# A change to a kernel

A Trainium2 kernel in raw Bass. Each change is traced through the code before it is run; then its result is given, and at the end why.

## The inputs

From the reference program:

~~~python
D_MODEL = 2048
BATCH = 1
SEQ = 512
DEPTH = 2
CHUNK = 64
HEAD_DIM = 64
D_MIX = D_MODEL
A_HEADS = (D_MIX // 2) // HEAD_DIM
A_WIDTH = A_HEADS * HEAD_DIM
A_LEFT_CHUNKS = 8
A_BAND = (A_LEFT_CHUNKS + 1) * CHUNK
MAX_REL_DIST = 128
B_HEADS = (D_MIX - A_WIDTH) // HEAD_DIM
B_WIDTH = B_HEADS * HEAD_DIM
B_KV_HEADS = max(1, B_HEADS // 8)
B_KV_WIDTH = B_KV_HEADS * HEAD_DIM
B_WINDOW = 128
B_BAND_CHUNKS = max(1, B_WINDOW // CHUNK)
B_BAND = B_BAND_CHUNKS * CHUNK
ROPE_THETA = 10000.0
EPS = 1e-6
NEG = -1e30
COL_SIZES = [A_WIDTH, A_WIDTH, A_WIDTH, A_WIDTH, B_WIDTH, B_KV_WIDTH, B_KV_WIDTH, B_WIDTH]
D_IN = sum(COL_SIZES)
SPLITS = [int(v) for v in np.cumsum(COL_SIZES)[:-1]]
kernel_name = "hybrid_chunked_relbias_swa_sink_gated"
_drawn_inputs = setup_inputs
def setup_inputs(seed: int = 0) -> dict:
    key = jax.random.key(seed)
    ks = jax.random.split(key, 8)
    x = jax.random.normal(ks[0], (BATCH, SEQ, D_MODEL), jnp.float32)
    norm_g = 1.0 + 0.02 * jax.random.normal(ks[1], (DEPTH, D_MODEL), jnp.float32)
    w_in = jax.random.normal(ks[2], (DEPTH, D_MODEL, D_IN), jnp.float32) * (D_MODEL ** -0.5)
    a_rel_bias = 0.1 * jax.random.normal(ks[3], (DEPTH, A_HEADS, 2 * MAX_REL_DIST + 1), jnp.float32)
    b_sinks = 0.5 * jax.random.normal(ks[4], (DEPTH, B_HEADS), jnp.float32)
    w_out = jax.random.normal(ks[5], (DEPTH, D_MIX, D_MODEL), jnp.float32) * (D_MIX ** -0.5)
    final_norm_g = 1.0 + 0.02 * jax.random.normal(ks[6], (D_MODEL,), jnp.float32)
    return {"x": x, "norm_g": norm_g, "w_in": w_in, "a_rel_bias": a_rel_bias,
            "b_sinks": b_sinks, "w_out": w_out, "final_norm_g": final_norm_g}
def setup_inputs(seed=0):
    import zlib
    import numpy as np
    out = dict(_drawn_inputs(seed))
    spreads = {}
    factors = {'norm_g': 8.0, 'a_rel_bias': 8.0, 'b_sinks': 8.0, 'final_norm_g': 2.79}
    for name, (base, spread) in spreads.items():
        noise = np.random.default_rng([zlib.crc32(name.encode()), seed]).standard_normal(out[name].shape)
        drawn = base * np.exp(spread * noise) if base else spread * noise
        out[name] = __import__('jax').numpy.asarray(drawn.astype(out[name].dtype))
    for name, factor in factors.items():
        out[name] = (out[name] * factor).astype(out[name].dtype)
    return out
~~~

## The kernel

This version passes the check below. Parts that the changes do not touch are left out, as marked.

~~~python
from contextlib import ExitStack
import numpy as np
import concourse.bass as bass
from concourse import mybir
F32 = mybir.dt.float32
F32R = mybir.dt.float32r
ALU = mybir.AluOpType
ACT = mybir.ActivationFunctionType
P = 128
SEQ = 512
D_MODEL = 2048
DEPTH = 2
# ... lines 13 to 23 left out
KT = D_MODEL // P
QT = SEQ // P
PAIRS = A_WIDTH // P
PTS = 4
# ... lines 28 to 37 left out
V_LAYER = PAIRS + 1
# ... lines 39 to 43 left out
SUM_K = 5
# ... lines 45 to 48 left out
SUM_PLACES = 3
SUM_TURNS = tuple(len(range(p, SUM_K, SUM_PLACES)) for p in range(SUM_PLACES))
PLAIN_FIRST = (SUM_PLACES * BLOCKS, SUM_PLACES * BLOCKS + PLAIN, SUM_PLACES * BLOCKS - PLAIN)
# ... lines 52 to 61 stand in the diff
IN_TURNS = (1, 2, 2, 2, 1)
HI_AHEAD = 3
LO_AHEAD = 2
# ... lines 65 to 93 left out
def trunk(nc, xT, w, rb, sinks, gains, cos, sin, eye, flip, ext, xs, ys, out):
    with ExitStack() as ctx:
# ... lines 96 to 99 left out
        def sem(name):
            return ctx.enter_context(nc.semaphore(name))
        with nc.sbuf_tensor("strips_tables", [P, 4, SEQ], F32) as strips_tables:
            strips = strips_tables[:, 0:2, :]
            cos_sb, sin_sb = strips_tables[:, 2, :], strips_tables[:, 3, :]
        y_sum_last = sb("y_sum_last", [P, 2, 2, SEQ], F32R)
        act_hi = sb("act_hi", [P, KT, SEQ], F32R)
        act_lo = sb("act_lo", [P, KT, SEQ], F32R)
        with nc.sbuf_tensor("xy", [P, KT, SEQ], F32) as xy:
            pass
        h_sum_t = sb("h_sum_t", [P, KT, SEQ], F32R)
# ... lines 111 to 115 left out
        v_st = sb("v_st", [P, 2048], F32R)
        probs = sb("probs", [P, 2, SEQ])
        with nc.sbuf_tensor("temp", [P, 7, SEQ], F32) as temp:
            pass
        temp_r = sb("temp_r", [P, 7, SEQ], F32R)
# ... lines 121 to 143 left out
        a_v = v_st[:, 0:1024].rearrange("p (t c) -> p t c", t=QT)
        v_own = v_st[:, 0:1024].rearrange("p (g t c) -> p g t c", g=2, t=QT)
        v_shift = v_st[:, 1024:2048].rearrange("p (g t c) -> p g t c", g=2, t=QT)
# ... lines 147 to 150 left out
        pt_b = [arena[:, Q_B + part * 2 * SEQ:Q_B + (part + 1) * 2 * SEQ].rearrange("p (b c) -> p b c", b=2)
                for part in range(2)]
        k_hi2, k_lo2 = k_st[:, 0, :, :], k_st[:, 1, :, :]
        ps_proj = [bank("ps_proj0"), bank("ps_proj1")]
        ps_s2 = ctx.enter_context(nc.psum_tensor("ps_s", [P, 2, SEQ], F32))
        ps_s = [ps_s2[:, 0, :], ps_s2[:, 1, :]]
        ps_t = [bank("ps_t0"), bank("ps_t1")]
        ps_o = [bank("ps_o0"), bank("ps_o1")]
# ... lines 159 to 169 left out
        presum = sem("presum")
        in_raw = [sem(f"in_raw{i}") for i in range(len(IN_FIRST))]
        in_done = sem("in_done")
        in_wsum = sem("in_wsum")
        in_copied = sem("in_copied")
        in_summed = sem("in_summed")
# ... lines 176 to 182 stand in the diff
        y_back = sem("y_back")
        first_done = sem("first_done")
# ... lines 185 to 257 left out
        def pair_a(L, a):
            return L * (2 * PAIRS) + a
# ... lines 260 to 281 left out
        def att_a(L, a):
            return pair_a(L, a), L * V_LAYER + a, step_a(L, a)
# ... lines 284 to 329 left out
        def y_sum(part, j):
# ... lines 331 to 334 left out
            first = (2048 if i == 3 else 0) + (part * 2 + r) * SEQ
            return buf[:, first:first + SEQ]
        def sum_banks(o):
            return (ps_proj, ps_t) if o % 2 else (ps_o, ps_s)
        def left_right(b):
            return b[:, 0:SEQ // 2], b[:, SEQ // 2:SEQ]
# ... lines 341 to 359 left out
        def in_passed(eng, L, u, j):
# ... lines 361 to 363 left out
            else:
                eng.wait_ge(in_done, L * (IN_PAIRS * 7 + PTS - 1) + (u * 14 + (half * 7 + i + PTS - 14)))
        def in_banks(pair):
            x, y = (ps_proj[0], ps_proj[1]), (ps_s[1], ps_t[1])
# ... lines 368 to 385 stand in the diff
        def carry_wait(eng):
            eng.sem_inc(carried, 1)
        @block.sync
        def _(sp):
# ... lines 390 to 416 left out
            def exchange(l, o):
                for s in range(2):
# ... lines 419 to 421 left out
                    if l < LAST:
                        sp.dma_start(xs[(j - 2) * P:(j - 1) * P, :], xy[:, j - 2, :]).then_inc(x_stored, 16)
# ... lines 424 to 431 left out
            def load_out(l):
# ... lines 433 to 450 left out
                if l < LAST:
                    for j in (OUT_TILES - 2, OUT_TILES - 1):
                        sp.wait_ge(x_ready, (l + 1) * KT + j + 1)
                        sp.dma_start(xs[j * P:(j + 1) * P, :], xy[:, j, :]).then_inc(x_stored, 16)
# ... lines 455 to 466 left out
            def keep_y(L, a):
                sp.wait_ge(y_done, pair_a(L, a) + 1)
                carry_wait(sp)
                sp.dma_start(ys[bass.ds(a * P, P), :], xy[:, Y_STAGE, :]).then_inc(y_kept, 16)
            def load_chunk(n, c):
                sp.dma_start(w_raw[:, n % 2, chunk(c)], w[n][:, chunk(c)]).then_inc(w_first[n][c], 16)
            def load_x(c):
                k, n = X_FIRST[c], X_TILES[c]
                sp.dma_start(xy[:, k:k + n, :], xT[:, k:k + n, :]).then_inc(x_in[c], 16)
# ... lines 476 to 494 left out
            with sp.Fori(0, DEPTH) as L:
# ... lines 496 to 528 left out
                sp.dma_start(xy[:, 0:PAIRS - 2, :], ys.rearrange("(t p) c -> p t c", p=P)).then_inc(y_back, 16)
# ... lines 530 to 560 left out
        def _(pe):
# ... lines 562 to 567 left out
            def project(T, s, pt, ready=None, ps=None, count=None, split=None):
                ps = ps_proj[s % 2] if ps is None else ps
                for k in range(pt * KC, (pt + 1) * KC):
                    if k % KC == 0:
                        if split is None:
                            pe.wait_ge(w_lo_done, T * PTS + (s * PTS + k // KC + 1))
                        else:
                            pe.wait_ge(w_lo_second, split)
                    if ready is not None:
                        ready(k)
                    last = k == KT - 1
                    mm = product(ps[:, :], s, k, k == 0, last)
                    if last:
                        mm.then_inc(proj_done, 1)
                if count is not None:
                    mm.then_inc(count, 1)
# ... lines 584 to 627 left out
            def scores_b(L, n):
# ... lines 629 to 631 left out
                if n == 0:
                    pe.wait_ge(k_done, L * V_LAYER + V_LAYER)
# ... lines 634 to 649 left out
            def values_b(L, n):
                kv = n // E_B // 2
                if n == 0:
                    pe.wait_ge(v_done, L * V_LAYER + V_LAYER)
# ... lines 654 to 656 left out
                for j, c, keys in blocks(n):
                    v = v_own if c % 2 or c == 0 else v_shift
                    for part in range(2):
                        mm = pe.matmul(ps_o[n % 2][:, j * 256:(j + 1) * 256], v[:, kv, c // 2, :],
                                       pt_b[part][:, n % 2, j * 256:(j + 1) * 256], start=part == 0, stop=part == 1,
                                       skip_group_check=True)
                mm.then_inc(o_done, 1)
            def attend(att, p):
                g, v, e0 = att
                if p in PV_A:
                    values_a(g, v, e0, PV_A.index(p))
                if p in TURN_A:
                    turn_a(e0, TURN_A.index(p))
                if p in SCORES_A:
                    scores_a(g, v, e0, SCORES_A.index(p))
# ... lines 672 to 678 left out
            def unit(T, att):
                for s in range(4):
                    if s > 1:
                        wait_bank(T, s)
                    for pt in range(PTS):
# ... lines 684 to 687 left out
                        project(T, s, pt)
            def sum_products_in(L, pair, i, n):
                (c1, c2), (pa, pb) = in_banks(pair)
                (c11, c12), (c21, _) = left_right(c1), left_right(c2)
                (p1, p6), (p5, p7) = left_right(pa), left_right(pb)
                h_hi = [left_right(act_hi[:, 2 * n + r, :]) for r in range(2)]
# ... lines 694 to 700 stand in the diff
                            (p7, S3, t_hi[0][1], t_lo[0][1]))
                for dst, b, hi, lo in products:
                    first = n == 0 and b in (W11, S1)
                    last = n == IN_SUM_K - 1 and dst not in (c11, c12, c21)
# ... lines 705 to 708 left out
                mm.then_inc(in_done, 1)
            def plain_products_in(pair, i, j):
                (c1, c2), _ = in_banks(pair)
                first = in_place(i).start
                for r, dst in enumerate((c1[:, :], c2[:, :])):
                    for k in range(2):
                        row = 2 * IN_SUM_K + 2 * j + k
                        cols = slice(first + (2 * r + k) * P, first + (2 * r + k + 1) * P)
                        last = j == KT // 2 - IN_SUM_K - 1 and k == 1
# ... lines 718 to 722 left out
                else:
                    mm.then_inc(in_done, 1)
            def unit_sums(T, L, u, att):
                for p in range(16):
                    attend(att, p)
                    if p == TURN_V_AT:
                        turn_v(T)
                    i = p % 8
                    kind, n = IN_CHUNKS[i]
                    q = pair_in(L, u, p)
                    if i == 0:
                        pe.wait_ge(in_summed, q * 4 + 4)
                    if i == 1:
                        pe.wait_ge(rows_added, q * 2 + (2 * L + 2))
                    pe.wait_ge(w_lo_done, T * PTS + (p + 1))
                    if kind == "s":
                        sum_products_in(L, p // 8, i, n)
                    else:
                        plain_products_in(p // 8, i, n)
# ... lines 742 to 751 left out
            def mean_square(L):
                pe.wait_ge(presum, L * 2 + 2)
# ... lines 754 to 757 left out
            def mean_square_half(h):
                sources = ((acc[1], presum, LAST * 2 + 3), (sq[0], half_sq, h * 2 + 1), (sq[1], half_sq, h * 2 + 2))
                for n, (src, ready, count) in enumerate(sources):
                    pe.wait_ge(ready, count)
# ... lines 762 to 840 left out
            for _ in range(WARM):
                pe.matmul(ps_t[0][:, 0:P], rstd[:, 0:P], rstd[:, 0:P], start=True, stop=True)
            for L in range(DEPTH):
                T = tile0(L)
                for pt in range(PTS):
                    project(T, 0, pt, ps=ps_t[0], ready=lambda k: pe.wait_ge(h_lo_done, L * KT + (k + 1)),
# ... lines 847 to 859 stand in the diff
                unit(T + A_SLOTS, att_a(L, PAIRS - 1))
                phase_b(L, T)
# ... lines 862 to 864 left out
                for pt in range(PTS):
                    for s in range(2):
# ... lines 867 to 869 left out
                        project(O, s, pt, ready=y_ready if s == 0 else None,
                                count=part_done if s == 0 and pt < PTS - 1 else None)
                for s in range(2):
                    pe.wait_ge(x_ready, L * KT + (KT + s + 1))
                    for pt in range(PTS):
                        project(O + 2, s, pt)
# ... lines 876 to 888 left out
        def _(act):
            def copy(dst, src, scale=1.0):
                return nc.scalar.activation(dst, src, ACT.Copy, scale=scale)
            def split_w(T, s, c, freed=None):
                if c == 0:
                    act.wait_ge(w_in[s % 2], T * 8 + ((s - s % 2) * 8 + 16))
                if freed is not None and c < PTS - 1:
                    act.wait_ge(freed[0], freed[1] + (c + 1))
                elif c == 0 or freed is not None:
                    act.wait_ge(proj_done, T + s)
                copy(w_hi[:, s % 2, chunk(c)], w_raw[:, s % 2, chunk(c)]).then_inc(w_hi_done, 1)
            def hi_v_a(v):
                act.wait_ge(v_turned, v + 1)
                copy(v_st[:, 0:1024].rearrange("p (t r c) -> p t r c", t=QT, c=64)[:, :, 0::3, :],
                     ps_o[0][:, :].rearrange("p (t r c) -> p t r c", t=QT, c=64)).then_inc(v_hi_done, 1)
# ... lines 904 to 966 left out
            def half_out(g, h, tile):
                act.wait_ge(o_done, g * 2 + (h + 1))
                copy(xy[64 * h:64 * h + 64, tile, :], ps_o[0][64 - 64 * h:128 - 64 * h, :]).then_inc(o_half, 1)
# ... lines 970 to 977 left out
            def attend(att, p, tile, other=lambda: None):
                g, v, e0 = att
                if p - 1 in SCORES_A:
                    normalise_a(e0, SCORES_A.index(p - 1))
                if p in TURN_A:
                    hi_p(g, e0, TURN_A.index(p))
                if p not in TURN_A:
                    other()
                if p in SCORES_A:
                    exp_a(e0, SCORES_A.index(p))
                if p in TURN_A:
                    other()
                if p in HALF_OUT_AT:
                    half_out(g, HALF_OUT_AT.index(p), tile)
# ... lines 992 to 1005 left out
            def scale_h(L, first, last):
                if first == 0:
# ... lines 1008 to 1024 stand in the diff
                    act.wait_ge(y_summed, (L * SUM_K + n + 1) * 4)
                    for j in (2 * n, 2 * n + 1):
                        copy(y_sum(0, j), xy[:, j, :]).then_inc(y_sum_hi, 1)
# ... lines 1028 to 1064 left out
            def hi_in(T, L, u, j):
                i = j % 8
                kind, n = IN_CHUNKS[i]
                if kind == "s":
                    act.wait_ge(in_wsum, (pair_in(L, u, j) * IN_SUM_K + (n + 1)) * 4)
# ... lines 1070 to 1083 left out
            def unit_sums(T, L, u, att, g, first=False, last=False):
                for p in range(16):
                    def other():
                        if last and p + HI_AHEAD >= 16:
                            hi_next(tile0(L) + A_SLOTS, L, p + HI_AHEAD - 16)
                        else:
                            hi_in(T, L, u, p + HI_AHEAD)
                    if p == HALF_OUT_AT[0]:
                        act.wait_ge(h_sum_lo, (L + 1) * (2 * IN_SUM_K))
# ... lines 1093 to 1099 stand in the diff
                    if p == TURN_V_AT:
                        hi_v_a(att[1])
                    if p % 8 == SUM_AT:
                        copy_p1(L, u, p)
                    if p == HI_Q_AT:
                        hi_q(lambda: act.wait_ge(proj_free, T + 1), g)
                    if p == HI_K_AT:
                        hi_k(lambda: act.wait_ge(proj_free, T + 2))
            def unit(T, L, att, nxt):
                hi_next(T, L, PTS - 1)
                for s in range(4):
                    for pt in range(PTS):
                        p = s * PTS + pt
                        attend(att, p, PAIRS - 1, lambda: split_w(T, s + 1, pt))
                        if p == TANH_AT:
                            gate(T - 2, t_gate)
                        if p == TURN_V_AT:
                            hi_v_a(att[1])
                        duties(T, L, p, nxt)
# ... lines 1119 to 1125 stand in the diff
                    if p == 11:
                        hi_k(lambda: act.wait_ge(rope_done, L * ROPES + 1))
                    if p == 12:
                        hi_q_b(L, 0, t_q)
            def phase_b(L, T, points, split):
                for point in points:
# ... lines 1132 to 1134 left out
                    if point == 1:
                        hi_v_b(L * V_LAYER + PAIRS)
                    if point in Q_AT:
                        for i in range(2):
                            hi_q_b(L, Q_AT.index(point) * 2 + 2 + i, t_queries(i))
# ... lines 1140 to 1152 left out
            def squares_first(js):
                for j in js:
                    if j >= 4:
                        act.wait_ge(acc_done[j % 2], j // 2 - 1)
                    nc.scalar.activation(sq_first(j), xy[:, j, :], ACT.Square).then_inc(sq_done, 1)
# ... lines 1158 to 1163 left out
            for L in range(DEPTH):
                T = tile0(L)
                load_table(1)
                for c in range(PTS):
# ... lines 1168 to 1173 left out
                    for k in range(c * KC, (c + 1) * KC):
                        if L < 1:
                            if k in X_FIRST:
                                act.wait_ge(x_in[X_FIRST.index(k)], 16)
                                act.sem_inc(x_ready, X_TILES[X_FIRST.index(k)])
                        act.wait_ge(x_ready, L * KT + (k + 1))
                        nc.scalar.activation(act_hi[:, k, :], xy[:, k, :], ACT.Copy,
# ... lines 1181 to 1187 left out
                    if L < 1:
                        squares_first((c * KC + 1, c * KC + 3))
                act.wait_ge(w_hi_second, L * PTS + PTS)
                act.sem_inc(w_hi_done, PTS)
# ... lines 1192 to 1199 stand in the diff
                        split_first(2, c, 32)
# ... lines 1201 to 1207 stand in the diff
                        if p == 2 * PTS + 2:
# ... lines 1209 to 1218 stand in the diff
                unit_sums(T + 4, L, 1, att_a(L, 0), pair_a(L, 1), first=True)
                with act.Fori(2, PAIRS - 1) as u:
                    unit_sums(T + u * 4, L, u, att_a(L, u - 1), pair_a(L, u))
                unit_sums(T + (PAIRS - 1) * 4, L, PAIRS - 1, att_a(L, PAIRS - 2), pair_a(L, PAIRS - 1), last=True)
                unit(T + A_SLOTS, L, att_a(L, PAIRS - 1), ("b", None))
                O = T + IN_TILES
                rows = (rows_done, L * ROWS_LAYER + (PTS - 1))
                parts = (part_done, L * (PTS - 1))
                def hi_y(k):
# ... lines 1228 to 1235 left out
                    copy(act_hi[:, k, :], xy[:, k, :]).then_inc(y_hi_done, 1)
# ... lines 1237 to 1239 left out
                def weights(point):
                    split_w(T + (A_SLOTS + 4), point // PTS + 1, point % PTS)
# ... lines 1242 to 1245 left out
                    if point == 55:
                        split_w(O, 1, 0, rows)
                phase_b(L, T, range(POINTS_B), weights)
                def last_weights(point):
                    if point == 56:
                        hi_ys(4, 8)
                    if 57 <= point < 60:
                        split_w(O, 1, point - 56, rows)
# ... lines 1254 to 1281 left out
            for h in range(2):
                for s in range(2):
# ... lines 1284 to 1286 left out
                    nc.scalar.activation(sq[s][:, tokens(h)], xy[:, LAST_PAIR + s, tokens(h)], ACT.Square).then_inc(half_sq, 1)
# ... lines 1288 to 1297 left out
        def _(dve):
# ... lines 1299 to 1303 left out
            def split_w(T, s, c):
                dve.wait_ge(w_hi_done, T * PTS + (s * PTS + c + 1))
                low(w_lo[:, s % 2, chunk(c)], w_raw[:, s % 2, chunk(c)],
                    w_hi[:, s % 2, chunk(c)].bitcast(F32)).then_inc(w_lo_done, 1)
# ... lines 1308 to 1381 left out
            def normalise_b(L, n):
# ... lines 1383 to 1388 left out
                for j0, nj, keys in runs(n):
# ... lines 1390 to 1393 left out
                    last = nc.vector.tensor_tensor(rows, rows, inverse, ALU.mult)
# ... lines 1395 to 1409 left out
            def sum_halves_b(L, n):
                dve.wait_ge(o_half, out_b(L, n) + 1)
                D, e = divmod(n, E_B)
                for h in range(2):
                    rows = slice(64 * h, 64 * h + 64)
                    y = xy[rows, PAIRS + 2 * D:PAIRS + 2 * D + 2, e * P:(e + 1) * P].rearrange("p r (j c) -> p r j c", j=2)
                    last = nc.vector.tensor_tensor(y, out_cols(n, rows, h), t_halves(n, rows), ALU.add)
                last.then_inc(o_sum, 1)
            def sum_halves(g, h, tile):
                dve.wait_ge(o_half, g * 2 + (h + 1))
                rows = slice(64 * h, 64 * h + 64)
                nc.vector.tensor_tensor(xy[rows, tile, :], ps_o[0][rows, :], xy[rows, tile, :], ALU.add).then_inc(o_sum, 1)
# ... lines 1422 to 1442 left out
            def attend(att, p, L, ab, tile, other=lambda: None):
                g, v, e0 = att
                if p in SCORES_A:
                    bias_a(v, L * PAIRS + ab, e0, SCORES_A.index(p))
                other()
                if p in TURN_A:
                    lo_p(e0, TURN_A.index(p))
                if p in SCORES_A:
                    invert(e0, SCORES_A.index(p))
                if p in SUM_HALVES_AT:
                    h = SUM_HALVES_AT.index(p)
# ... lines 1454 to 1463 left out
                for n in at_point(point, 0):
                    bias_b(L, n)
# ... lines 1466 to 1476 stand in the diff
                        take(T, 2, t_graw, 0.5, ps=ps_o[0])
                if kind == "b":
# ... lines 1479 to 1482 left out
                    if p == 12:
                        lo_k(L * V_LAYER + PAIRS)
                    if p == 12:
                        dve.wait_ge(k_done, L * V_LAYER + V_LAYER)
# ... lines 1487 to 1496 left out
            def sum_of_products_in(L, u, p):
                q = pair_in(L, u, p)
                done = q * 4 + 4
                (p1, p6), (p5, p7) = (left_right(b) for b in in_banks(p // 8)[1])
                (w1l, w1r), (w2l, w2r) = left_right(in_w1), left_right(in_w2)
                dve.wait_ge(in_copied, q + 1)
                nc.vector.tensor_tensor(w2r, p6, w1l, ALU.add).then_inc(in_summed, 1)
                dve.wait_ge(in_summed, done + 1)
                nc.vector.tensor_tensor(w2l, p7, w2r, ALU.add).then_inc(in_summed, 1)
                nc.vector.tensor_tensor(w1r, p5, w2r, ALU.add).then_inc(in_summed, 1)
                dve.wait_ge(in_summed, done + 3)
# ... lines 1508 to 1523 left out
            def unit_sums(T, L, u, att, ab, g, v, first=False, last=False):
                for p in range(16):
                    def other():
                        if last and p + LO_AHEAD >= 16:
                            lo_next(tile0(L) + A_SLOTS, p + LO_AHEAD - 16)
                        else:
                            lo_in(T, p + LO_AHEAD)
                    if p == 0 and not first:
                        take_pair(T - 4, L, u - 1, 1, GATES_VALUES)
                    if p == 8:
                        take_pair(T, L, u, 0, QUERIES_KEYS)
                    attend(att, p, L, ab, Y_STAGE, other)
                    if p == 0 and not first:
# ... lines 1537 to 1543 stand in the diff
                    if p == GATE_AT:
                        gate(att[0])
                    if p % 8 == SUM_AT:
                        sum_of_products_in(L, u, p)
                    if p == LO_Q_AT:
# ... lines 1549 to 1572 stand in the diff
                    lo_next(T, c)
                for s in range(4):
                    for pt in range(PTS):
                        p = s * PTS + pt
                        def other():
                            if p == 0:
                                lo_next(T, PTS - 1)
                            else:
                                split_w(T, (p - 1) // PTS + 1, (p - 1) % PTS)
# ... lines 1582 to 1591 left out
                split_w(T, 4, PTS - 1)
# ... lines 1593 to 1626 left out
            def sum_y(L, n):
                dve.wait_ge(y_lo_done, L * KT + (2 * n + 2))
                y11, y12 = left_right(xy[:, 2 * n, :])
                y21, y22 = left_right(xy[:, 2 * n + 1, :])
                done = (L * SUM_K + n) * 4
                nc.vector.tensor_tensor(y11, y12, y11, ALU.subtract).then_inc(y_summed, 1)
                dve.wait_ge(y_summed, done + 1)
                nc.vector.tensor_tensor(y12, y22, y12, ALU.subtract).then_inc(y_summed, 1)
                dve.wait_ge(y_summed, done + 2)
                nc.vector.tensor_tensor(y22, y22, y11, ALU.subtract).then_inc(y_summed, 1)
                dve.wait_ge(y_summed, done + 3)
                nc.vector.tensor_tensor(y21, y21, y22, ALU.subtract).then_inc(y_summed, 1)
            def lo_y_sums(L, n):
                for j in (2 * n, 2 * n + 1):
                    dve.wait_ge(y_sum_hi, L * (2 * SUM_K) + (j + 1))
                    low(y_sum(1, j), xy[:, j, :], y_sum(0, j).bitcast(F32)).then_inc(y_sum_lo, 1)
            def sum_w(l, o, n):
                done = (nth(l, o) * SUM_K + n) * 4
# ... lines 1645 to 1647 left out
                dve.wait_ge(w_summed, done + 1)
                nc.vector.tensor_tensor(b[S2], b[S1], b[W11], ALU.subtract).then_inc(w_summed, 1)
                nc.vector.tensor_tensor(b[S3], b[W11], b[S3], ALU.subtract).then_inc(w_summed, 1)
                dve.wait_ge(w_summed, done + 3)
                nc.vector.tensor_tensor(b[S4], b[W12], b[S2], ALU.subtract).then_inc(w_summed, 1)
# ... lines 1653 to 1655 left out
            def sum_of_products(l, o):
                (p1, p6), (p5, p7) = (left_right(b) for b in sum_banks(o)[1])
                done = nth(l, o) * 6
                dve.wait_ge(p1_copied, nth(l, o) + 1)
                nc.vector.tensor_tensor(u_sum, p6, w1[:, 0:SEQ // 2], ALU.add).then_inc(p_summed, 1)
                dve.wait_ge(p_summed, done + 1)
                nc.vector.tensor_tensor(w2[:, 0:SEQ // 2], p7, u_sum, ALU.add).then_inc(p_summed, 1)
                nc.vector.tensor_tensor(w1[:, SEQ // 2:SEQ], p5, u_sum, ALU.add).then_inc(p_summed, 1)
                dve.wait_ge(p_summed, done + 2)
                nc.vector.tensor_tensor(w2[:, SEQ // 2:SEQ], p5, w2[:, 0:SEQ // 2], ALU.add).then_inc(p_summed, 1)
                for s, rows in enumerate((w1, w2)):
                    dve.wait_ge(p_summed, done + 3 + s)
                    dve.wait_ge(res_in[s], (l * (OUT_TILES // 2) + o + 1) * 16)
                    nc.vector.tensor_tensor(rows, rows, res[s], ALU.add).then_inc(p_summed, 1)
            def add_products(l, o):
                dve.wait_ge(proj_done, tile0(l) + IN_TILES + 2 * o + 3)
                for s, rows in enumerate((w1, w2)):
                    dve.wait_ge(p_summed, nth(l, o) * 6 + 5 + s)
                    nc.vector.tensor_tensor(xy[:, 2 * o + s, :], sum_banks(o)[0][s][:, :], rows, ALU.add).then_inc(x_ready, 1)
# ... lines 1675 to 1715 left out
            def presum_squares(L):
                dve.wait_ge(acc_done[0], L * (KT // 2) + KT // 2)
                dve.wait_ge(acc_done[1], L * (KT // 2 - 1) + (KT // 2 - 1))
                nc.vector.tensor_tensor(acc[1], acc[1], acc[0], ALU.add).then_inc(presum, 1)
                dve.wait_ge(sq_done, L * KT + KT)
                dve.wait_ge(presum, L * 2 + 1)
                nc.vector.tensor_tensor(acc[1], acc[1], sq[1], ALU.add).then_inc(presum, 1)
# ... lines 1723 to 1733 left out
            def sum_odd(L, j, half, src=sq[1], count=None):
                dve.wait_ge(sq_done, L * KT + (j + 1) if count is None else count)
# ... lines 1736 to 1752 left out
            for L in range(DEPTH):
                T = tile0(L)
                for c in range(PTS):
                    if L < 1:
                        split_w(0, 0, c)
                    for k in range(c * KC, (c + 1) * KC):
# ... lines 1759 to 1762 left out
                        low(act_lo[:, k, :], xy[:, k, :], act_hi[:, k, :].bitcast(F32),
# ... lines 1764 to 1776 left out
                for pt in range(PTS - 1):
                    split_w(T, 2, pt)
                if L < 1:
                    sums_even_first((0, 2))
                split_w(T, 2, PTS - 1)
                if L < 1:
                    sums_even_first(range(4, KT, 2))
                for s in (2, 3):
                    for pt in range(PTS):
                        p = s * PTS + pt
                        if p == 2 * PTS + 1:
# ... lines 1788 to 1810 stand in the diff
                if L > 0:
                    nc.vector.memset(strips[64:P, :, SEQ - CHUNK:SEQ], NEG).then_inc(strips_set, 1)
                    dve.wait_ge(strips_set, 1)
                    dve.wait_ge(x_stored, 16 * OUT_TILES)
                    carry_wait(dve)
                unit_sums(T + 4, L, 1, att_a(L, 0), 0, pair_a(L, 1), L * V_LAYER + 1, first=True)
                with dve.Fori(2, PAIRS - 1) as u:
                    unit_sums(T + u * 4, L, u, att_a(L, u - 1), u - 1, pair_a(L, u), L * V_LAYER + u)
                u = PAIRS - 1
                unit_sums(T + u * 4, L, u, att_a(L, u - 1), u - 1, pair_a(L, u), L * V_LAYER + u, last=True)
                unit(T + A_SLOTS, L, att_a(L, PAIRS - 1), PAIRS - 1, ("b", None, None))
                O = T + IN_TILES
                def lo_ys(first, last):
                    for k in range(first, last):
                        dve.wait_ge(y_hi_done, L * KT + (k + 1))
                        low(act_lo[:, k, :], xy[:, k, :], act_hi[:, k, :].bitcast(F32)).then_inc(y_lo_done, 1)
                def weights(point):
                    split_w(T + (A_SLOTS + 4), point // PTS + 1, point % PTS)
# ... lines 1829 to 1832 left out
                    if point == 55:
                        split_w(O, 1, 0)
                def last_weights(point):
                    if point == 56:
                        lo_ys(4, 8)
                    if 57 <= point < 60:
                        split_w(O, 1, point - 56)
# ... lines 1840 to 1842 left out
                    if 60 <= point < 63:
                        split_w(O, 2, point - 60)
# ... lines 1845 to 1850 left out
                split_w(O, 2, PTS - 1)
# ... lines 1852 to 1895 left out
            nc.vector.tensor_tensor(acc[1], acc[1], acc[0], ALU.add).then_inc(presum, 1)
# ... lines 1897 to 1908 left out
        def _(pool):
            def sum_even(L, j, half, src=sq[0], count=None):
                pool.wait_ge(sq_done, L * KT + (j + 1) if count is None else count)
# ... lines 1912 to 1917 left out
            def rope(n, src, L, i):
# ... lines 1919 to 1922 left out
                nc.gpsimd.tensor_tensor(t_cos, src, cos_sb[:, :], ALU.mult).then_inc(rope_cos, 1)
                pool.wait_ge(swapped, r * 64 + 64)
# ... lines 1925 to 1936 stand in the diff
                pool.wait_ge(h_summed, done + 2)
                nc.gpsimd.tensor_tensor(y22, y22, y11, ALU.subtract).then_inc(h_summed, 1)
                pool.wait_ge(h_summed, done + 3)
                nc.gpsimd.tensor_tensor(y21, y21, y22, ALU.subtract).then_inc(h_summed, 1)
            def sum_w_in(L, u, j):
                i = j % 8
                n = IN_CHUNKS[i][1]
                done = pair_in(L, u, j) * (4 * IN_SUM_K) + n * 4
# ... lines 1945 to 1947 left out
                pool.wait_ge(in_wsum, done + 1)
                nc.gpsimd.tensor_tensor(b[S2], b[S1], b[W11], ALU.subtract).then_inc(in_wsum, 1)
                nc.gpsimd.tensor_tensor(b[S3], b[W11], b[S3], ALU.subtract).then_inc(in_wsum, 1)
                pool.wait_ge(in_wsum, done + 3)
                nc.gpsimd.tensor_tensor(b[S4], b[W12], b[S2], ALU.subtract).then_inc(in_wsum, 1)
            pool.wait_ge(ext_made, 1)
# ... lines 1954 to 1961 stand in the diff
                            sum_w_in(L, u, j)
                B = tile0(L) + A_SLOTS
# ... lines 1964 to 2034 left out
~~~

## The check

Each version is built for the chip and then run in the instruction-level simulator with its race detector on. The run must end, and the outputs must be finite and agree with the reference within bounds. A version can fail by a data race, a semaphore race, a deadlock, NaN or inf, wrong values, a read of memory that it has not written, or a refusal by the build. The simulator fills memory that was never written with NaN and refuses most reads of bytes that still belong to an earlier tile.

## Change 1, to the kernel above

~~~diff
--- before.py
+++ after.py
@@ -52,10 +52,11 @@
 W11, W12, S3, W22, S1, S2, S4 = range(7)
 IN_SUM_K = 5
 IN_CHUNKS = (("p", 0), ("s", 0), ("s", 1), ("s", 2), ("s", 3), ("s", 4), ("p", 1), ("p", 2))
-H_ORDER = (4, 0, 1, 2, 3)
-H_SUMS_AT = (10, 11, 13, 14)
-H_SUMS_AFTER = {1: 1, 3: 2, 4: 4}
-SCALE_AT = {8: (0, 5), 9: (5, 7), 10: (7, 2 * IN_SUM_K)}
+H_HI_AT = ({8: 0, 10: 1, 11: 2, 13: 3}, {8: 0, 9: 1, 10: 2, 12: 3, 14: 4})
+H_LO_AT = ({9: 0, 14: 1}, {9: 0, 10: 1, 11: 2, 13: 3, 15: 4})
+SCALE_AT = ({8: (6, 8), 9: (8, 2 * IN_SUM_K)}, {})
+SQUARES_AT = (13, 8)
+SPREAD_AT = (18, 12)
 IN_PAIRS = 2 * (PAIRS - 1)
 IN_PLACE = (0, 1, 2, 3, 4, 1, 2, 3)
 IN_FIRST = (0, PLAIN, PLAIN + BLOCKS, PLAIN + 2 * BLOCKS, PLAIN + 3 * BLOCKS)
@@ -176,7 +177,6 @@
         rows_added = sem("rows_added")
         h_scaled = sem("h_scaled")
         h_summed = sem("h_summed")
-        last_summed = sem("last_summed")
         h_sum_hi = sem("h_sum_hi")
         h_sum_lo = sem("h_sum_lo")
         y_kept = sem("y_kept")
@@ -368,18 +368,13 @@
             return (y, x) if pair else (x, y)
         def h_sum(part, j):
             n, r = divmod(j, 2)
-            at = part * 2 + r
-            if n < 2:
-                return h_sum_t[:, 8 + 4 * n + at, :]
-            if n == 4:
-                return (y_sum_last[:, 1, r, :] if part == 0 else v_st[:, 1536:2048] if r else temp_r[:, 3, :])
-            if n == 3 and part:
-                return h_sum_t[:, 7, :] if r else v_st[:, 1024:1536]
-            if n == 2:
-                return h_sum_t[:, at, :]
-            return h_sum_t[:, 4 + r, :]
-        def h_tiles():
-            return [2 * n + r for n in H_ORDER for r in range(2)]
+            if part == 0 and n == 2:
+                return y_sum_last[:, 1, r, :]
+            if part == 0 and n == 3:
+                return v_st[:, 1024 + r * SEQ:1024 + (r + 1) * SEQ]
+            if part == 0 and n == 4:
+                return h_sum_t[:, 7, :] if r else temp_r[:, 3, :]
+            return h_sum_t[:, ((10, 14), (12, 0, 2, 4, 8))[part][n] + r, :]
         in_w1, in_w2 = t_sw, t_cos
         def score_bank(e):
             return ps_o[1] if e % 2 else ps_s[0]
@@ -694,7 +689,7 @@
                 h_lo = [left_right(act_lo[:, 2 * n + r, :]) for r in range(2)]
                 t_hi = [left_right(h_sum(0, 2 * n + r)) for r in range(2)]
                 t_lo = [left_right(h_sum(1, 2 * n + r)) for r in range(2)]
-                pe.wait_ge(h_sum_lo, (L * IN_SUM_K + H_ORDER.index(n) + 1) * 2)
+                pe.wait_ge(h_sum_lo, (L * IN_SUM_K + n + 1) * 2)
                 products = ((c11, W12, h_hi[1][0], h_lo[1][0]), (c12, S4, h_hi[1][1], h_lo[1][1]),
                             (c21, W22, t_hi[1][0], t_lo[1][0]), (p1, W11, h_hi[0][0], h_lo[0][0]),
                             (p5, S1, t_hi[0][0], t_lo[0][0]), (p6, S2, t_hi[1][1], t_lo[1][1]),
@@ -847,13 +842,15 @@
                             count=first_done if pt < PTS - 1 else None)
                     project(T, 1, pt, ps=ps_o[1], split=L * PTS + (pt + 1))
                 for s in (2, 3):
-                    for pt in range(PTS):
-                        project(T, s, pt, ps=ps_o[0] if s == 2 else ps_t[1], count=in_done if s == 3 and pt < PTS - 1 else None)
-                        if s == 2 and pt == PTS - 2:
+                    def root_between(k):
+                        if (s - 2) * KT + k == SQUARES_AT[L]:
                             mean_square(L)
                             pe.wait_ge(const_in, 16 * N_CONST)
-                        if s == 2 and pt == PTS - 1:
+                        if (s - 2) * KT + k == SPREAD_AT[L]:
                             spread(L)
+                    for pt in range(PTS):
+                        project(T, s, pt, ready=root_between, ps=ps_o[0] if s == 2 else ps_t[1],
+                                count=in_done if s == 3 and pt < PTS - 1 else None)
                 with pe.Fori(1, PAIRS) as u:
                     unit_sums(T + u * 4, L, u, att_a(L, u - 1))
                 pe.wait_ge(in_summed, (L + 1) * (IN_PAIRS * 4) + 4)
@@ -1008,17 +1005,14 @@
                     act.wait_ge(h_lo_done, L * KT + KT)
                     if L > 0:
                         act.wait_ge(x_stored, 16 * OUT_TILES)
-                for k in h_tiles()[first:last]:
+                for k in range(first, last):
                     nc.scalar.activation(xy[:, k, :], xy[:, k, :], ACT.Copy,
                                          scale=gain_sb[:, L * KT + k:L * KT + k + 1]).then_inc(h_scaled, 1)
-            def hi_h_sums(L, m):
-                if m == 0:
-                    act.wait_ge(last_summed, (L + 1) * 4)
-                else:
-                    act.wait_ge(h_summed, (L * (IN_SUM_K - 1) + m) * 4)
-                if m in H_SUMS_AFTER:
-                    act.wait_ge(h_sum_lo, (L * IN_SUM_K + H_SUMS_AFTER[m]) * 2)
-                for j in h_tiles()[2 * m:2 * m + 2]:
+            def hi_h_sums(L, n):
+                act.wait_ge(h_summed, (L * IN_SUM_K + n + 1) * 4)
+                if n == IN_SUM_K - 1:
+                    act.wait_ge(h_sum_lo, (L * IN_SUM_K + n) * 2)
+                for j in (2 * n, 2 * n + 1):
                     copy(h_sum(0, j), xy[:, j, :]).then_inc(h_sum_hi, 1)
             def hi_y_sums(L, first, last):
                 for n in range(first, last):
@@ -1093,7 +1087,7 @@
                         act.wait_ge(y_kept, L * (16 * (PAIRS - 2)) + u * 16)
                         carry_wait(act)
                     attend(att, p, Y_STAGE, other)
-                    if p == 1 and first:
+                    if p == 1 and first and L < 1:
                         hi_h_sums(L, IN_SUM_K - 1)
                     if p == TANH_AT:
                         gate(T - 2, t_gate)
@@ -1119,7 +1113,7 @@
             def duties(T, L, p, nxt):
                 kind, g = nxt
                 if kind == "a_first":
-                    if p == 12:
+                    if p == 11:
                         hi_q(lambda: act.wait_ge(proj_free, T + 1), g)
                         hi_k(lambda: act.wait_ge(proj_free, T + 2))
                 if kind == "b":
@@ -1192,8 +1186,11 @@
                 if L > 0:
                     square(L, KT - 2, KT // 2 - 1, 0)
                     square(L, KT - 1, KT // 2 - 1, 1)
-                    for pt in range(PTS):
+                    scale_h(L, 0, 5)
+                    for pt in range(PTS - 1):
                         split_w(T, 2, pt, (first_done, L * (PTS - 1)))
+                    scale_h(L, 5, 2 * IN_SUM_K)
+                    split_w(T, 2, PTS - 1, (first_done, L * (PTS - 1)))
                 if L < 1:
                     for c in range(PTS - 1):
                         act.wait_ge(first_done, c + 1)
@@ -1201,7 +1198,11 @@
                     squares_first((0, 2))
                     act.wait_ge(proj_done, 2)
                     split_first(2, PTS - 1, 32)
-                    squares_first(range(4, KT, 2))
+                    scale_h(L, 0, 2)
+                    for j in range(4, KT, 2):
+                        squares_first((j,))
+                        if j < 12:
+                            scale_h(L, j // 2, j // 2 + 1)
                 for s in (2, 3):
                     for pt in range(PTS):
                         p = s * PTS + pt
@@ -1209,10 +1210,10 @@
                             root(L)
                         if s == 2:
                             split_w(T, 3, pt)
-                        if p in SCALE_AT:
-                            scale_h(L, *SCALE_AT[p])
-                        if p in H_SUMS_AT:
-                            hi_h_sums(L, H_SUMS_AT.index(p))
+                        if p in SCALE_AT[L]:
+                            scale_h(L, *SCALE_AT[L][p])
+                        if p in H_HI_AT[L]:
+                            hi_h_sums(L, H_HI_AT[L][p])
                         if s == 3 and pt > 0:
                             hi_in(T, L, 1, pt - 1)
                         duties(T, L, p, ("a_first", pair_a(L, 0)))
@@ -1466,11 +1467,11 @@
             def duties(T, L, p, nxt):
                 kind, g, v = nxt
                 if kind == "a_first":
-                    if p == 12:
+                    if p == 11:
                         dve.wait_ge(ext_out, 16)
                         take(T, 0, t_q, ps=ps_t[0])
                         take(T, 1, t_k, ps=ps_o[1])
-                    if p == 13:
+                    if p == 12:
                         lo_q(g)
                         lo_k(v)
                     if p == 14:
@@ -1537,7 +1538,7 @@
                         scale_pair(L, u - 1, 1, GATES_VALUES)
                     if p == 8:
                         scale_pair(L, u, 0, QUERIES_KEYS)
-                    if p < 2 and first:
+                    if p < 2 and first and L < 1:
                         lo_h_sums(L, p + 3)
                     if p == TURN_V_AT:
                         lo_v_a(att[1])
@@ -1549,24 +1550,11 @@
                         lo_q(g)
                     if p == LO_K_AT:
                         lo_k(v)
-            def sum_last_h(L):
-                n = H_ORDER[0]
-                dve.wait_ge(h_scaled, L * (2 * IN_SUM_K) + 2)
-                y11, y12 = left_right(xy[:, 2 * n, :])
-                y21, y22 = left_right(xy[:, 2 * n + 1, :])
-                nc.vector.tensor_tensor(y11, y12, y11, ALU.subtract).then_inc(last_summed, 1)
-                dve.wait_ge(last_summed, L * 4 + 1)
-                nc.vector.tensor_tensor(y12, y22, y12, ALU.subtract).then_inc(last_summed, 1)
-                dve.wait_ge(last_summed, L * 4 + 2)
-                nc.vector.tensor_tensor(y22, y22, y11, ALU.subtract).then_inc(last_summed, 1)
-                dve.wait_ge(last_summed, L * 4 + 3)
-                nc.vector.tensor_tensor(y21, y21, y22, ALU.subtract).then_inc(last_summed, 1)
-            def lo_h_sums(L, m):
-                if m == 0:
-                    dve.wait_ge(presum, L * 2 + 2)
-                for i in (2 * m, 2 * m + 1):
-                    j = h_tiles()[i]
-                    dve.wait_ge(h_sum_hi, L * (2 * IN_SUM_K) + (i + 1))
+            def lo_h_sums(L, n):
+                if n > 0:
+                    dve.wait_ge(h_sum_lo, (L * IN_SUM_K + n) * 2)
+                for j in (2 * n, 2 * n + 1):
+                    dve.wait_ge(h_sum_hi, L * (2 * IN_SUM_K) + (j + 1))
                     low(h_sum(1, j), xy[:, j, :], h_sum(0, j).bitcast(F32)).then_inc(h_sum_lo, 1)
             def unit(T, L, att, ab, nxt):
                 for c in range(LO_AHEAD, PTS - 1):
@@ -1788,23 +1776,21 @@
                             presum_squares(L)
                         if p == 2 * PTS + 2:
                             invert_root(L)
-                        if p == 3 * PTS:
+                        if p == 2 * PTS + 3:
                             take_rstd(L)
                         duties(T, L, p, ("a_first", pair_a(L, 0), L * V_LAYER))
                         if s == 2:
                             split_w(T, 3, pt)
                         elif pt > PTS - 1 - LO_AHEAD:
                             lo_in(T + 4, pt - (PTS - LO_AHEAD))
-                        if p == 9:
-                            sum_last_h(L)
-                        if p in H_SUMS_AT[:2]:
-                            lo_h_sums(L, H_SUMS_AT.index(p))
+                        if p in H_LO_AT[L]:
+                            lo_h_sums(L, H_LO_AT[L][p])
                 dve.wait_ge(k_done, L * V_LAYER + 1)
                 take(T, 3, t_v, ps=ps_t[1])
                 dve.wait_ge(proj_free, T + 4)
                 dve.sem_inc(rows_added, 2)
-                lo_h_sums(L, 2)
                 if L < 1:
+                    lo_h_sums(L, 2)
                     dve.wait_ge(const_in, 16 * N_CONST)
                     nc.vector.tensor_scalar(nsink[:, :], psink[:, :], -1.0, None, ALU.mult).then_inc(nsink_set, 1)
                     dve.wait_ge(nsink_set, 1)
@@ -1925,12 +1911,11 @@
                 nc.gpsimd.tensor_tensor(t_sw, t_sw, sin_sb[:, :], ALU.mult).then_inc(rope_cos, 1)
                 pool.wait_ge(rope_cos, r * 2 + 2)
                 nc.gpsimd.tensor_tensor(src, t_cos, t_sw, ALU.add).then_inc(rope_done, 1)
-            def sum_h(L, m):
-                n = H_ORDER[m]
-                pool.wait_ge(h_scaled, L * (2 * IN_SUM_K) + (2 * m + 2))
+            def sum_h(L, n):
+                pool.wait_ge(h_scaled, L * (2 * IN_SUM_K) + (2 * n + 2))
                 y11, y12 = left_right(xy[:, 2 * n, :])
                 y21, y22 = left_right(xy[:, 2 * n + 1, :])
-                done = L * (4 * IN_SUM_K - 4) + (m - 1) * 4
+                done = L * (4 * IN_SUM_K) + n * 4
                 nc.gpsimd.tensor_tensor(y11, y12, y11, ALU.subtract).then_inc(h_summed, 1)
                 pool.wait_ge(h_summed, done + 1)
                 nc.gpsimd.tensor_tensor(y12, y22, y12, ALU.subtract).then_inc(h_summed, 1)
@@ -1954,8 +1939,8 @@
             pool.dma_start(ext, ext_sb[:, :]).then_inc(ext_out, 16)
             pool.wait_ge(const_in, 16 * N_CONST)
             with pool.Fori(0, DEPTH) as L:
-                for m in range(1, IN_SUM_K):
-                    sum_h(L, m)
+                for n in range(IN_SUM_K):
+                    sum_h(L, n)
                 with pool.Fori(1, PAIRS) as u:
                     for j in range(16):
                         if IN_CHUNKS[j % 8][0] == "s":
~~~

### Trace

1. Hunks in order.
- Constants: `H_ORDER`, `H_SUMS_AT` and `H_SUMS_AFTER` go; per-layer `H_HI_AT`, `H_LO_AT`, `SCALE_AT`, `SQUARES_AT`, `SPREAD_AT` come.
- Semaphore `last_summed` goes.
- `h_sum` is a new map over `h_sum_t`, `y_sum_last`, `v_st`, `temp_r`; `h_tiles` goes.
- PE: wait in `sum_products_in`; `mean_square` and `spread` move inside projections s=2, 3.
- ACT: `scale_h` in tile order, `hi_h_sums` waits, n=4 in the unit only for L=0, `hi_q`/`hi_k` at p=11, scaling interleaved with splits and squares.
- DVE: takes at 11, lo_q/lo_k at 12, `sum_last_h` gone, `lo_h_sums` rewritten, `take_rstd` at 11.
- Pool: `sum_h` covers five n, with `done` at 20 per layer.

2. The map. Part 0: n=0 gives tiles 10, 11; n=1 gives 14, 15; n=2 gives `y_sum_last[:, 1, r]`; n=3 gives `v_st` 1024:1536 and 1536:2048; n=4 gives `temp_r[:, 3]` and tile 7. Part 1: 12-13, 0-1, 2-3, 4-5, 8-9. All fifteen `h_sum_t` tiles named are distinct; tile 6 is unused and all are below KT=16. `h_sum_t` is allocated right after `xy` closes with the same shape, so tile j is taken as `xy[:, j, :]`. Every h sum is read from xy tiles 0 to 9, so each overwrite inside that range needs checking.

3. Does a lo write destroy a live sum? lo n=1 writes tiles 0, 1. Their readers are hi n=0 (covered by `h_sum_hi`, in ACT order) and lo n=0, covered by `dve.wait_ge(h_sum_lo, (L * IN_SUM_K + n) * 2)` = 2. lo n=2 writes 2, 3 after h_sum_lo 4; lo n=3 writes 4, 5 after 6. lo n=4 writes 8, 9 over its own source at equal addresses, after hi n=4 has read it. Pool's last write of each pair precedes hi through h_summed 4(n+1). No live tile is lost.

4. Tile 7 is written by hi of j=9, while lo of j=7 reads it. `hi_h_sums` with n=4 waits h_sum_lo (5L+4)*2: 8 in layer 0, 18 in layer 1, the full n=3. Tile 6, if it is the unseen `Y_STAGE`, is protected by `act.wait_ge(h_sum_lo, (L + 1) * (2 * IN_SUM_K))`.

5. Tiles 10 to 15 still hold x. Layer 0: ACT squares read them; the odd ones run in the c loop, the even ones by `range(4, KT, 2)`, all before p=8 on ACT. DVE's act_lo reads end before `h_lo_done` 16, waited in `scale_h` at first=0. DVE writes 12, 13 only after `h_sum_hi` 1 and 2, which follow the squares. Layer 1: the stores to `xs` read these tiles; `scale_h(L, 0, 5)` waits `x_stored` 16*OUT_TILES before anything is overwritten. Squares 14 and 15 precede it on ACT.

6. Is a tile scaled before its square? Layer 0: scale 0, 1 comes after squares 0, 2 and the odd ones. Then j=4 scales 2, j=6 scales 3, j=8 scales 4 (squared two trips earlier), j=10 scales 5; j=12 and 14 scale nothing. At p=8 tiles 6, 7 are scaled; at p=9, 8 and 9. Ten in total, each once. Layer 1: 0-4, then 5-9. Square readers of the same tile stand first on ACT's FIFO, which the Trainium skill calls strict. The nearest pair is square 2 followed by scale 2, which has `acc_done`/`proj_done` waits and several instructions between; in the others a whole square instruction stands between (square 4, then scale 2, square 6, scale 3, square 8, then scale 4). Square only reads the tile, and the following scale rewrites exactly the same view in place.

7. The presum wait in `lo_h_sums` is removed. It guarded a write into `temp_r[:, 3]` or `v_st` 1536, plausibly shared with `sq[1]`. Those bytes are now ACT's: v_st at p=13 (L0) or 12 (L1), temp_r at unit p=1 or p=14, y_sum_last at p=11 or 10. `root(L)` at p=10 stands before them in ACT's stream; it needs PE's mean square, and `mean_square` waits `presum` 2L+2. The root's own wait is left out, but its input is that sum. Writes before p=10 touch only h_sum_t, which the final norm shows cannot hold acc or sq, as all xy is live there.

8. Counts. h_summed: layer 0 ends at 20, layer 1 n=0 starts with done=20; ACT waits (5+0+1)*4=24, matching. h_scaled for L=1, n=4: 10+10=20, the total. h_sum_hi: 10 per layer, in j order on both sides. PE's s chunks come in order 0..4, waiting 2, 4, 6, 8, 10; at L=1 12 to 20. The printed users of `last_summed` are all deleted.

9. Can layer 0 deadlock? DVE p=8 splits slot 3 chunk 0; p=9 does presum. PE's mean square at index 13 (s=2, k=13) needs only slot 2 chunk 3 and presum. ACT root at 10, DVE invert at 10. Index 18 is s=3, k=2: `w_lo_done` T*4+13 comes from DVE p=8, then `spread`. DVE `take_rstd` at 11 follows. ACT `hi_q` at 11 waits DVE takes at 11, and DVE's split at 11 needs only ACT's split, earlier in the same p. lo_q at 12 follows hi_q at 11. Lo n: 0 at 9, 1 at 14, 2 after the loop, 3 and 4 at unit p=0, 1; hi n: 8, 10, 11, 13, then unit p=1, which waits for lo n=3 at DVE p=0. No cycle.

10. Layer 1: hi at 8, 9, 10, 12, 14; lo at 9, 10, 11, 13, 15. hi n=4 at p=14 waits lo n=3 at DVE 13, which needs hi n=3 at ACT 12. DVE p=14 `lo_in` 0 needs ACT p=13; DVE p=15 `lo_in` 1 needs ACT p=14 after hi n=4. Mean square at s=2, k=8 waits DVE p=9, whose previous split of slot 3 chunk 0 waits ACT `proj_done` T+3. Taken bare, that would demand slot 2 finished, a cycle. Resolving with passing code: `act.wait_ge(proj_done, 2)` frees slot 0 for layer 0, and `add_products` waits O + 2*o + 3 for the two tiles of pair o finished, so the counter carries one extra. T+3 then means slots 0 and 1, both done before slot 2. The cycle opens. Spread at k=12 needs chunk 3 of slot 2 and invert at p=10, both reachable.

11. PSUM: accumulation runs in `ps_o[0]` (s=2) and `ps_t[1]` (s=3), with root matmuls now between k steps. Per the Trainium skill's PSUM page, a first_mm clears the whole bank's bits on the quadrants it writes, so the root banks must differ. The earlier mean square already ran mid-group of s=2, excluding `ps_o[0]`, and spread's result was read by DVE during s=3, which argues against `ps_t[1]`. The bank of the mean square is left out: if it were `ps_t[1]`, layer 0's s=3, k=0 would start before root reads it. No printed line shows that.

12. Indexing `SCALE_AT[L]` and the rest uses Python loop values on PE, ACT and DVE; in `sum_h` pool uses its register only in arithmetic. The copies are F32 to F32R tiles of 512 columns, SBUF only.

13. Weighing: aliasing, counts and the circular waits all close; the residue is the unseen bank of the mean square. The riskiest new access is hi of j=9 into tile 7, closed by `act.wait_ge(h_sum_lo, (L * IN_SUM_K + n) * 2)`. The forecast is that the check will be passed.

Verdict before the run: it passes the check (chance of passing: 77 in 100).

### Result

The version passed the check. It also gave the right result on a Trainium2 chip.

## Why change 1 passed

A near version failed with a data race:

~~~text
PsumBankConflict: PSUM bank conflict (core 0): DVE READ(ps_s) and the earlier PE WRITE(ps_s) both use PSUM bank 3, partitions 0-31, and nothing orders them: the earlier instruction is PE instruction #4946 and engine DVE is only synchronized with PE instructions through #4921.
Prior Instruction I-4724 :  PE Matmult out=[dt.float32@ps_s_set+512:[[1024, 128], [1, 256]]] in=[dt.float32r@act_hi_set:[[8192, 128], [1, 256]], dt.float32r@w_hi_set+512:[[4096, 128], [1, 128]]] start_tensor_calc=True stop_tensor_calc=False tile_size=(128, 128) tile_position=(0, 0) 
[cut]
~~~

From that version to this one:

~~~diff
--- before.py
+++ after.py
@@ -1088,5 +1088,5 @@
                         carry_wait(act)
                     attend(att, p, Y_STAGE, other)
-                    if p == 1 and first:
+                    if p == 1 and first and L < 1:
                         hi_h_sums(L, IN_SUM_K - 1)
                     if p == TANH_AT:
@@ -1218,5 +1218,5 @@
                             hi_in(T, L, 1, pt - 1)
                         duties(T, L, p, ("a_first", pair_a(L, 0)))
-                unit_sums(T + 4, L, 1, att_a(L, 0), pair_a(L, 1), first=L < 1)
+                unit_sums(T + 4, L, 1, att_a(L, 0), pair_a(L, 1), first=True)
                 with act.Fori(2, PAIRS - 1) as u:
                     unit_sums(T + u * 4, L, u, att_a(L, u - 1), pair_a(L, u))
@@ -1539,5 +1539,5 @@
                     if p == 8:
                         scale_pair(L, u, 0, QUERIES_KEYS)
-                    if p < 2 and first:
+                    if p < 2 and first and L < 1:
                         lo_h_sums(L, p + 3)
                     if p == TURN_V_AT:
@@ -1800,5 +1800,5 @@
                     dve.wait_ge(x_stored, 16 * OUT_TILES)
                     carry_wait(dve)
-                unit_sums(T + 4, L, 1, att_a(L, 0), 0, pair_a(L, 1), L * V_LAYER + 1, first=L < 1)
+                unit_sums(T + 4, L, 1, att_a(L, 0), 0, pair_a(L, 1), L * V_LAYER + 1, first=True)
                 with dve.Fori(2, PAIRS - 1) as u:
                     unit_sums(T + u * 4, L, u, att_a(L, u - 1), u - 1, pair_a(L, u), L * V_LAYER + u)
~~~

The easiest place to break was the flag `first`. In layer 1 the last h sums moved into the loop before the units (`H_HI_AT[1]` ends with `14: 4`, `H_LO_AT[1]` with `15: 4`), so unit 1 has to skip them. On DVE, however, `first` also decides `if p == 0 and not first: take_pair(T - 4, L, u - 1, 1, GATES_VALUES)` and the matching `scale_pair`.

The near version passed `first=L < 1`. In layer 1, unit 1 then took pair 1 of a unit 0 that the sum scheme never computes. `in_banks(1)` puts those results in `ps_s[1]` and `ps_t[1]`. PE meanwhile writes pair 0's p1 product to the left half of `ps_s[1]`. The message reports a DVE read against a PE write in `ps_s`. The prior instruction it prints has 256 columns at `ps_s_set+512`, moving data at the start of `act_hi_set`, and the start flag but not the stop flag. That is likely p1 of sum chunk 0, though the lines that set its stop flag are left out; the message does not name the source lines.

This version keeps `first=True` and puts the layer test only on the h sums: `if p == 1 and first and L < 1` and `if p < 2 and first and L < 1`. The deciding rule, that two engines' accesses to one PSUM bank and quadrant must be ordered, is in the message and on the PSUM page. Among what keeps the reused xy tiles right are the counts on `h_summed`, `h_sum_hi` and `h_sum_lo`, together with the waits on `h_lo_done` and `x_stored` in `scale_h`, the `acc_done` waits in `squares_first` and the root's wait.

The trace in hindsight. The forecast was right. Steps 3, 4 and 8 carried the aliasing and count part and recount correctly. Step 6 is false in "The nearest pair is square 2 followed by scale 2": square 0 to scale 0 is nearer, with only square 2, waits and `split_first` between, while square 2 also has scales 0 and 1 and square 4 behind it. No step examined that `first` also gates `take_pair`, the risk that the near run exposed; step 1 only listed the new condition. Step 7's claim about where acc and sq live, step 10's extra `proj_done` count and step 11's bank for the mean square rested on left-out lines or inference. The passes, in the simulator and on the chip, show no failure from those three.

To carry over. When work guarded by a first-iteration flag becomes conditional on the layer, list every other statement that the flag gates and narrow only the moved work, since here the same flag also suppressed a PSUM read of a pair that the sum scheme had not computed.
